# A change to a kernel

A Trainium2 kernel in Tile. Each change is traced through the code before it is run; then its result is given, and at the end why.

## The inputs

From the reference program:

~~~python
D_MODEL = 2048
BATCH = 1
SEQ = 512
DEPTH = 1
CHUNK = 64
PLE_DIM = 256
EPS = 1e-6
A_HEADS = 8
A_HEAD_DIM = 128
A_WIDTH = A_HEADS * A_HEAD_DIM
IDX_HEADS = 16
IDX_DIM = 64
TOPK_MAX = 256
R_HEADS = 8
R_KEY_DIM = 128
R_VAL_DIM = 128
R_WIDTH = R_HEADS * R_VAL_DIM
ROPE_BASE = 10000.0
N_BUCKETS = 32
MAX_DISTANCE = 128
SPLITS = (A_WIDTH, A_WIDTH, A_WIDTH, A_WIDTH,
          IDX_HEADS * IDX_DIM, IDX_DIM, IDX_HEADS,
          R_HEADS * R_KEY_DIM, R_HEADS * R_KEY_DIM,
          R_WIDTH, R_WIDTH,
          D_MODEL, D_MODEL)
IN_WIDTH = int(sum(SPLITS))
SPLIT_POINTS = tuple(int(s) for s in np.cumsum(SPLITS)[:-1])
kernel_name = 'hybrid_dsa_retention_gated_block'
_drawn_inputs = setup_inputs
def setup_inputs(seed: int = 0) -> dict:
    key = jax.random.key(seed)
    ks = jax.random.split(key, 14)
    f32 = jnp.float32
    x = jax.random.normal(ks[0], (BATCH, SEQ, D_MODEL), f32)
    p = jax.random.normal(ks[1], (DEPTH, BATCH, SEQ, PLE_DIM), f32)
    offsets = jax.random.randint(ks[2], (BATCH, 1), 0, 64) * CHUNK
    positions = (offsets + jnp.arange(SEQ)[None, :]).astype(jnp.int32)
    w_in = jax.random.normal(ks[3], (DEPTH, D_MODEL, IN_WIDTH), f32) * D_MODEL ** -0.5
    norm_gain = 1.0 + 0.02 * jax.random.normal(ks[4], (DEPTH, D_MODEL), f32)
    w_a_out = jax.random.normal(ks[5], (DEPTH, A_WIDTH, D_MODEL), f32) * A_WIDTH ** -0.5
    w_b_out = jax.random.normal(ks[6], (DEPTH, R_WIDTH, D_MODEL), f32) * R_WIDTH ** -0.5
    w_o = jax.random.normal(ks[7], (DEPTH, D_MODEL, D_MODEL), f32) * D_MODEL ** -0.5
    ret_gn_gain = 1.0 + 0.02 * jax.random.normal(ks[8], (DEPTH, R_WIDTH), f32)
    w_ple = jax.random.normal(ks[9], (DEPTH, PLE_DIM, D_MODEL), f32) * PLE_DIM ** -0.5
    w_ple_gate = jax.random.normal(ks[10], (DEPTH, D_MODEL, D_MODEL), f32) * D_MODEL ** -0.5
    rel_bias = 0.5 * jax.random.normal(ks[11], (N_BUCKETS, A_HEADS), f32)
    final_gain = 1.0 + 0.02 * jax.random.normal(ks[12], (D_MODEL,), f32)
    return {'x': x, 'p': p, 'positions': positions, 'w_in': w_in, 'norm_gain': norm_gain,
            'w_a_out': w_a_out, 'w_b_out': w_b_out, 'w_o': w_o, 'ret_gn_gain': ret_gn_gain,
            'w_ple': w_ple, 'w_ple_gate': w_ple_gate, 'rel_bias': rel_bias,
            'final_gain': final_gain}
def setup_inputs(seed=0):
    import zlib
    import numpy as np
    out = dict(_drawn_inputs(seed))
    spreads = {}
    factors = {'norm_gain': 4.383, 'ret_gn_gain': 8.0, 'rel_bias': 3.247, 'final_gain': 2.908}
    for name, (base, spread) in spreads.items():
        noise = np.random.default_rng([zlib.crc32(name.encode()), seed]).standard_normal(out[name].shape)
        drawn = base * np.exp(spread * noise) if base else spread * noise
        out[name] = __import__('jax').numpy.asarray(drawn.astype(out[name].dtype))
    for name, factor in factors.items():
        out[name] = (out[name] * factor).astype(out[name].dtype)
    return out
~~~

## The kernel

This version passes the check below. Parts that the changes do not touch are left out, as marked.

~~~python
import collections
import contextlib
import heapq
import math
import concourse.bass as bass
import concourse.tile as tile
from concourse import mybir
F32 = mybir.dt.float32
F32R = mybir.dt.float32r
BF = mybir.dt.bfloat16
I32 = mybir.dt.int32
AF = mybir.ActivationFunctionType
OP = mybir.AluOpType
L = 512
# ... lines 15 to 19 left out
NEG = -1e30
TOFF = [0, 128, 384, 768]
# ... lines 22 to 29 left out
def block_kernel(tc, xT, pT, posb, posq, w_in, w_v, w_ik, w_a, w_b, w_o, w_ple, w_gate,
                 w_gt, w_pt, fgb, tab, gains, cst, dec, out, out_a, out_b):
    nc = tc.nc
    pe, dve, act, pool, sp = nc.tensor, nc.vector, nc.scalar, nc.gpsimd, nc.sync
    with contextlib.ExitStack() as ctx:
        cp = ctx.enter_context(tc.tile_pool(name="consts", bufs=1))
        up = ctx.enter_context(tc.tile_pool(name="slots", bufs=U_BUFS))
        bp = ctx.enter_context(tc.tile_pool(name="big", bufs=BIG_BUFS))
        wp = ctx.enter_context(tc.tile_pool(name="weights", bufs=W_BUFS))
        sm = ctx.enter_context(tc.tile_pool(name="small", bufs=8))
        pp = ctx.enter_context(tc.tile_pool(name="psum", bufs=8, space=bass.MemoryType.PSUM))
        dp = ctx.enter_context(tc.tile_pool(name="dram", bufs=1, space=bass.MemoryType.DRAM))
        if MANUAL:
            ctx.enter_context(tc.manual_schedule())
        def U(name, dt=F32):
            return up.tile([128, L], dt, name=name, tag="u")
        def B(name, dt=F32):
            return bp.tile([128, 1280], dt, name=name, tag="b")
        def P(name):
            return pp.tile([128, L], F32, name=name, tag="p")
# ... lines 50 to 58 left out
        state = {"raw": 0, "split": 0, "rate": BG_RATE}
        in_raws = set()
        def raw(src, k0, nk, cols, plus=None):
            raws.append((src, k0, nk, cols, plus))
            return len(raws) - 1
        def block(src, chunks, cols=128):
            ids, k0 = [], 0
            for nk in chunks:
                ids.append(len(units))
                units.append((raw(src, k0, nk, cols), None, nk, cols))
                k0 += nk
            return ids
        def block_pair(s1, s2):
            b11, b12, b21, b22 = (s1, 0), (s2, 0), (s1, 8), (s2, 8)
            first = len(units)
            t = raw(*b12, 8, 128, b22)
            w11, w21, w22 = (raw(*b, 8, 128) for b in (b11, b21, b22))
            for r, plus in ((t, b11), (w11, b12), (w21, None), (w22, None), (t, w21), (t, None), (w11, None)):
                units.append((r, plus, 8, 128))
            return list(range(first, first + 7))
        def view(t, nk, cols):
            return t.rearrange("p a c -> p (a c)")[:, 0:nk * cols].rearrange("p (a c) -> p a c", c=cols)
        def add_block(r, b):
            src, k0 = b
            pool.dma_start(out=raw_tiles[r], in_=src[:, k0:k0 + 8, :], accum_op=OP.add)
        def load_to(n):
            need = max((u[0] for u in units[:n]), default=-1) + 1
            while state["raw"] < need:
                i = state["raw"]
                src, k0, nk, cols, plus = raws[i]
                if nk * cols <= L and i < 4:
                    t = U("wraw4").rearrange("p (a c) -> p a c", c=128)
                else:
                    t = wp.tile([128, 8, 128], F32, name="wraw", tag="wraw", bufs=RAW_BUFS)
                sp.dma_start(view(t, nk, cols), src[:, k0:k0 + nk, :])
                raw_tiles[i] = t
                if plus is not None:
                    add_block(i, plus)
                state["raw"] += 1
        def split_to(n):
            while state["split"] < min(n, len(units)):
                i = state["split"]
# ... lines 101 to 105 left out
                if i in in_raws:
                    t = wp.tile([128, 2, 512], F32R, name="whl", tag="wraw", bufs=RAW_BUFS)
                    h, l = t[:, 0:1], t[:, 1:2]
                elif nk * cols == L:
                    h, l = (U(n, F32R).rearrange("p (a c) -> p a c", c=cols) for n in ("wh4", "wl4"))
                else:
                    h, l = (view(wp.tile([128, 8, 128], F32R, name=n, tag=n), nk, cols) for n in ("wh", "wl"))
                act.activation(h, raw, AF.Copy)
                def rest(r=r, plus=plus, l=l, raw=raw, h=h):
                    if unfinished.pop(r, None) is None:
# ... lines 116 to 119 left out
                    elif plus is not None:
                        add_block(r, plus)
                unfinished[r] = rest
                later(1, rest)
                loaded[i] = (h, l)
                state["split"] += 1
        todo = collections.deque()
# ... lines 127 to 129 left out
        def later(n, f):
            if n <= 0:
                return f()
            tick[1] += 1
            heapq.heappush(soon, (tick[0] + n, tick[1], f))
        def step():
# ... lines 136 to 138 left out
            f = todo.popleft() if todo else None
            if f is not None:
# ... lines 141 to 143 left out
        def drain():
            while todo or soon:
                step()
        def ksteps(ids):
            return [(i, k) for i in ids for k in range(units[i][2])]
        def gemms(jobs, ahead=None, order=None, each=None):
            pss = [P(j[4]) for j in jobs]
            seqs = [ksteps(j[0]) for j in jobs]
            late = order is not None
            order = order or range(len(seqs[0]))
            for s in order:
                for ps, seq, (_, w, parts, c, _) in zip(pss, seqs, jobs):
                    i, k = seq[s]
                    if k == 0:
                        split_to(i + (ahead or AHEAD) - (late and s > 0))
# ... lines 159 to 162 left out
                    pe.matmul(o, h[:, k, w], a, start=(s == order[0]), stop=False)
                    pe.matmul(o, h[:, k, w], b, start=False, stop=False)
                    pe.matmul(o, l[:, k, w], a, start=False, stop=(s == order[-1]))
                    step()
                if each is not None:
                    each(s)
            return pss
        ALL = slice(0, L)
        def gemm(ids, parts, name, c=ALL, order=None):
# ... lines 172 to 182 stand in the diff
                f(t, x, y)
                done(t[:, LO], t[:, HI], i, c)
            def last():
                copy("e3", p)
                out(dve.tensor_sub, p, E["pv"], 1, HI)
                out(dve.tensor_add, r, E["e3"], 1, LO)
            after = {
                0: lambda: copy("pv", v),
                1: lambda: copy("e1", p),
                2: lambda: out(dve.tensor_sub, q, E["e1"], 0, LO),
                4: lambda: copy("e2", p),
                5: lambda: out(dve.tensor_sub, v, E["e2"], 0, HI),
                6: last,
            }
            banks = (v, p, q, r, p, v, p)
            runs = [(n, range(8), True) for n in range(7)]
            if late:
                runs[0:2] = [(n, range(7), False) for n in (0, 1)] + [(n, (7,), True) for n in (0, 1)]
            count = 0
            for n, ks, end in runs:
                i, o = ids[n], banks[n]
                if ks[0] == 0:
                    split_to(i + AHEAD - (late and n == 1))
                    load_to(i + AHEAD + LOADS)
                parts = (1, 0) if n in (4, 6) else (0, 1)
                for part in parts:
                    w, c = loaded[i][part], (ALL, LO)[part]
                    for k in ks:
                        pe.matmul(o[:, c], w[:, k], X[PRODUCTS[n]][k][:, c], start=(n < 4 and part == 0 and k == 0),
                                  stop=(part == parts[1] and k == 7), skip_group_check=True)
                        count += 1
                        if count % 2 == 0:
# ... lines 215 to 220 stand in the diff
            def parts(n, k, src, sign=1.0):
                t = U(name + n, F32R)
                act.activation(t[:, LO], src, AF.Copy, scale=sign)
                if sign > 0:
# ... lines 225 to 234 stand in the diff
                dve.tensor_sub(t2[:, LO], x[:, LO], x[:, HI])
                dve.tensor_sub(t1[:, LO], x[:, HI], y[:, HI])
                dve.tensor_sub(t1[:, HI], x[:, LO], t1[:, LO])
                dve.tensor_sub(t2[:, HI], y[:, LO], t1[:, HI])
            def one(k, i):
                if i == 0:
                    parts("a11", k, lo(k)[:, LO], -1.0)
                    parts("a12", k, hi(k)[:, LO])
                elif i == 1:
                    sums(k)
                    parts("s3", k, T[k][1][:, LO])
                elif i == 2:
                    parts("s1", k, T[k][0][:, LO])
                    parts("s2", k, T[k][0][:, HI])
                else:
                    parts("s4", k, T.pop(k)[1][:, HI])
                    parts("a22", k, hi(k)[:, HI])
            return X, one
        X_STEPS = 4
        K8 = (8, 8)
        col = lambda g, m: w_in[g + m]
        AQ, AK, AZ, IQ, RQ, RK, RZ, GA, GB = 0, 8, 16, 24, 32, 40, 48, 56, 72
        u_ik = block(w_ik, (2, 2, 4, 4, 4), 208)
        u_iq = [None] + [block(col(IQ, m), K8) for m in range(1, 8)]
        u_rv, u_av = ([block(w_v[i], (2,) * 8, 512) for i in g] for g in ((0, 1), (2, 3)))
        u_r, u_g = [], []
        for h in range(NH):
            u_r.append(block_pair(col(RQ, h), col(RK, h)))
            for n in (2 * h, 2 * h + 1):
                g, m = ((GB, 2 * n), (GA, 2 * n - 16))[n >= 8]
                u_g.append(block_pair(col(g, m), col(g, m + 1)))
        u_rz = [block_pair(col(RZ, m), col(RZ, m + 1)) for m in range(0, NH, 2)]
        u_qk = [block_pair(col(AQ, h), col(AK, h)) for h in range(NH)]
        u_az = [block_pair(col(AZ, h), col(AZ, h + 1)) for h in range(0, NH, 2)]
        u_wb = [block(w_b[m], (8,)) for m in range(16)]
        PAIRED = [m + 8 * i for m in range(8) for i in range(2)]
# ... lines 271 to 277 stand in the diff
        sp.dma_start(g_sb, gains)
        ng, fg, gn = g_sb[:, 0:16], g_sb[:, 16:32], g_sb[:, 32:40]
        xs = []
        for k in range(KT):
            if k in (1, 2, 4, 8, 12):
                load_to(state["raw"] + 1)
            if k < 10:
                t = U("xk")
                sp.dma_start(t, xT[:, k, :])
                xs.append(t)
            elif k % 2 == 0:
                t = B("xk2")
                sp.dma_start(t[:, 0:1024].rearrange("p (a c) -> p a c", a=2), xT[:, k:k + 2, :])
                xs += [t[:, 0:512], t[:, 512:1024]]
        cs = cp.tile([128, 130], F32, name="cs")
        ident, invf, halfpi = cs[:, 0:128], cs[:, 128:129], cs[:, 129:130]
# ... lines 294 to 312 stand in the diff
        wact = cp.tile([128, 16], F32, name="wact")
        act.activation(wact, mhalf, AF.Copy)
        ps_w = P("ps_warm")
        for i in range(WARM):
            pe.matmul(ps_w, warm[:, 0:128], warm, start=(i == 0), stop=(i == WARM - 1))
        def x_split(k):
            h = U("hh", F32R)
            l = U("hl", F32R)
            act.activation(h, xs[k], AF.Copy, scale=ng[:, k:k + 1])
            dve.scalar_tensor_tensor(l, xs[k], ng[:, k:k + 1], h.bitcast(F32), op0=OP.mult, op1=OP.subtract)
            hparts.append((h, l))
        def rstd_nat(name, ts=range(NT)):
            ps = P("ps_ms")
            for t in ts:
                pe.matmul(ps[:, t:t + 1], acc[0][:, tok(t)], ones[:, 0:1], start=True, stop=True)
            r = cp.tile([128, NT], F32, name=name)
# ... lines 329 to 332 left out
        def bcast(r, name, ts=range(NT)):
# ... lines 334 to 338 left out
            act.activation(o[:, c], ps[:, c], AF.Copy)
# ... lines 340 to 346 left out
        sp.dma_start(cs, cst)
        sp.dma_start(pos_i, posb)
        sp.dma_start(posq_i, posq)
        sp.dma_start(tb, tab)
        for k in range(2, KT):
            todo.append(lambda k=k: x_split(k))
            if k in (4, 5):
                todo.append(None)
            if k == 11:
                todo.extend([None] * 5)
        for k in range(KT):
            todo.extend([lambda k=k: rms_acc(xs[k], k), None])
        ps_ikw, ps_iq0 = gemms([(u_ik, slice(0, 80), hparts, ALL, "ps_ikw"),
                                (u_ik, slice(80, 208), hparts, slice(128, L), "ps_iq")], 2)
        def iq_split(ps):
            ta = U("ta", F32R)
            tz = U("tz", F32R)
            act.activation(ta[0:64, 128:], ps[0:64, 128:], AF.Copy)
            act.activation(tz[64:128, 128:], ps[64:128, 128:], AF.Copy)
# ... lines 366 to 368 left out
        R = {}
        kraw = U("kraw")
        act.activation(kraw[:80, :], ps_ikw[:80, :], AF.Copy)
        ix = iq_split(ps_iq0)
        def f_sum():
            dve.tensor_add(acc[0], acc[0], acc[1])
        def f_rnat():
            R["nat"] = rstd_nat("r_nat")
            acc[0] = acc[1] = None
            r2w = cp.tile([128, NT], F32, name="r2w")
            dve.tensor_mul(r2w, R["nat"], R["nat"])
            dve.tensor_scalar(r2w, r2w, 2.0 ** -5, None, op0=OP.mult)
            R["r2w"] = r2w
        wq = cp.tile([128, NT, 16], F32, name="wq")
        def f_keys1():
# ... lines 384 to 389 left out
            for t in range(NT):
                c = slice(128 * t, 128 * t + 64)
                dve.tensor_scalar(kn[:, c], ps[:, c], R["nat"][:, t:t + 1], None, op0=OP.mult)
                dve.tensor_scalar(wq[:, t, :], ps[:, 128 * t + 64:128 * t + 80], R["r2w"][:, t:t + 1], None,
# ... lines 394 to 399 left out
            R["k"] = kn, kmv, krs
        def f_keys2():
            kn, kmv, krs = R["k"]
# ... lines 403 to 408 left out
            R["kd"] = kd
        def f_keys3():
            ps = P("ps_kT")
            for t in range(NT):
                pe.transpose(ps[:, tok(t)], R["kd"][:, tok(t)], ident)
            ikh = U("ikh", F32R)
            ikl = U("ikl", F32R)
            act.activation(ikh, ps, AF.Copy)
            dve.tensor_sub(ikl, ps, ikh.bitcast(F32))
            R["ik"] = ikh, ikl
        relf = U("relf")
        thr = cp.tile([128, 128], F32, name="thr")
        d3 = cp.tile([128, 3, 32], BF, name="d3")
        def f_bcast():
            R["b"] = bcast(R["nat"], "r_b")[0]
        def f_pos():
            rel_i = U("rel_i", I32)
            pool.tensor_tensor(rel_i, pos_i, pos_i[:, 0:1].to_broadcast([128, L]), op=OP.subtract)
# ... lines 427 to 430 left out
            dl = cp.tile([128, 32], F32, name="dl")
# ... lines 432 to 436 left out
        def f_rope1():
# ... lines 438 to 443 left out
            R["ang"], R["kk"] = ang, kk
        def f_turns(i):
            ang = R["ang"]
            for c in (PI_A, PI_B, PI_C, PI_D)[2 * i:2 * i + 2]:
                dve.scalar_tensor_tensor(ang, R["kk"], -c, ang, op0=OP.mult, op1=OP.add)
            if i:
                dve.tensor_scalar(ang, ang, PI_CLAMP, -PI_CLAMP, op0=OP.min, op1=OP.max)
        def f_rope2():
            ang = R["ang"]
# ... lines 453 to 456 left out
            act.activation(ct, ang, AF.Sin, scale=-1.0, bias=halfpi)
            dve.tensor_scalar(st[0:64, :], st[0:64, :], -1.0, None, op0=OP.mult)
            R["ct"], R["st"] = ct, st
        N3 = [None] * 3
        todo.extend(N3 * 3 + [f_sum] + N3 * 3 + [f_rnat] + N3 * 3 + [f_bcast, None, f_keys1] + N3 * 3 + [f_keys2] + N3 * 2 + [f_keys3] + N3 * 2)
        later(80, f_pos)
        later(96, f_rope1)
        later(104, lambda: f_turns(0))
        later(112, lambda: f_turns(1))
        later(120, f_rope2)
        def index_score(n, lhsT, t):
            ikh, ikl = R["ik"]
# ... lines 469 to 473 left out
            rl = U("relu")
            act.activation(rl[:, :ln], ps[:, :ln], AF.Relu)
            if n == 0 and t == 1:
                R["isc"] = B("isc")
            a = R["isc"][:, IOFF[t]:IOFF[t] + ln]
            if n == 0:
                dve.tensor_scalar(a, rl[:, :ln], wq[:, t, n:n + 1], None, op0=OP.mult)
            else:
                dve.scalar_tensor_tensor(a, rl[:, :ln], wq[:, t, n:n + 1], a, op0=OP.mult, op1=OP.add)
        def index_tile(m, ix):
            todo.extend(N3)
            for s in range(2):
                for t in range(1, NT):
                    todo.append(lambda s=s, t=t: index_score(2 * m + s, ix[s], t))
        index_tile(0, ix)
# ... lines 489 to 496 stand in the diff
            dve.memset(mneg[:, 0:128], 0.0)
            dve.memset(mneg[0:64, 64:128], NEG)
        todo.append(f_masks)
        state["rate"] = BG_RATES[0]
        def topk_round(t, last):
            a = R["isc"][:, IOFF[t]:IOFF[t] + 128 * (t + 1)]
            m8 = S("m8", 8)
# ... lines 504 to 516 stand in the diff
            t, gs = b
            ln = 128 * (t + 1)
            if i == 0:
                bias_e[b] = bp.tile([128, 2560], BF, name="mk", tag="b")
            q = 4 * gs[i // 4] + i % 4
            dve.tensor_scalar(bias_e[b][:, ln * i:ln * i + ln], relf[:, :ln], thr[:, q:q + 1], None, op0=OP.is_ge)
        def bias_mm(b):
# ... lines 524 to 534 left out
        def bias_out(b, ps):
# ... lines 536 to 538 left out
            act.activation(e[:, :ln * len(gs)], ps[:, :ln * len(gs)], AF.Copy)
            for n, g in enumerate(gs):
                dst = bass.AP(tensor=scr.tensor, offset=scr.offset + 16 * (g % 8) * 1280 + TOFF[t],
                              ap=[[1280, 16], [128 * 1280, NH], [1, ln]])
                later(4 * n, lambda dst=dst, n=n: act.dma_start(dst, e[:, ln * n:ln * n + ln]))
# ... lines 544 to 546 left out
        hd = dp.tile([56, 128, L], F32, name="hd")
        x_at = {(n, k): hd[8 * i + k] for i, n in enumerate(PRODUCTS) for k in range(8)}
        xn = {}
        def xn_load(k):
            for i in (k, k + 8):
                xn[i] = U("xn")
                sp.dma_start(xn[i], xT[:, i, :])
        def xn_norm(k):
            for i in (k, k + 8):
                dve.scalar_tensor_tensor(xn[i], xn[i], ng[:, i:i + 1], R["b"], op0=OP.mult, op1=OP.mult)
        _, h_step = combos(lambda k: xn[k], lambda k: xn[k + 8], "h", lambda n, k: x_at[n, k])
        bg.append(lambda: xn_load(0))
        for k in range(8):
            if k < 7:
                bg.append(lambda k=k: xn_load(k + 1))
            bg.append(lambda k=k: xn_norm(k))
            bg.extend([lambda k=k, i=i: h_step(k, i) for i in range(X_STEPS)])
        for r in range(16):
            for t in range(1, NT):
                bg.append(lambda r=r, t=t: topk_round(t, r == 15))
        bg.append(mask_store)
        banks = [(t, tuple(range(8 * t + g, 8 * t + g + n))) for t, n in enumerate((4, 2, 1, 1)) for g in range(0, 8, n)]
        for n in range(0, len(banks), 2):
            two = banks[n:n + 2]
            bg.extend([lambda b=b, i=i: bias_mask(b, i) for b in two for i in range(4 * len(b[1]))])
            bg.append(lambda two=two: later(6, lambda: bias_banks(two)))
        def split(src, name, lag=0):
            h = U(name + "h", F32R)
            l = U(name + "l", F32R)
            later(lag, lambda: act.activation(h, src, AF.Copy))
            later(lag and lag + 1, lambda: dve.tensor_sub(l, src, h.bitcast(F32)))
            return h, l
# ... lines 579 to 582 left out
        def values(ids, name, each=lambda s: None):
            pss = [P("ps_vn") for _ in range(NT)]
            seq = ksteps(ids)
            for s, (i, k) in enumerate(seq):
# ... lines 587 to 596 left out
                each(s)
            return pss
        def normal(ps, name, t, dt=F32):
            v = U(name, dt)
            act.activation(v, ps, AF.Copy, scale=R["nat"][:, t:t + 1])
            return v
        yd, bd, zd, qd, kd = (dp.tile([NH, 128, L], F32, name=n) for n in ("yd", "bd", "zd", "qd", "kd"))
        vd = dp.tile([2, 7, 128, L], F32, name="vd")
        rd = dp.tile([2, NT, 128, L], F32, name="rd")
        def retention(h):
# ... lines 607 to 609 left out
            sp.dma_start(dect[:, 0:257], dec[:, h, :])
            sp.dma_start(rv.rearrange("p (t c) -> p t c", t=NT), rd[h // 4, :, :, hc].rearrange("t p c -> p t c"))
            ct, st = R["ct"], R["st"]
            E = {}
            def rotate(i, o):
                E[i] = o
                b = U("rb")
                act.activation(b[0:64, :], o[64:128, :], AF.Copy)
                act.activation(b[64:128, :], o[0:64, :], AF.Copy)
                later(3, lambda: dve.tensor_mul(o, o, ct))
                later(5, lambda: dve.tensor_mul(b, b, st))
                later(7, lambda: dve.tensor_add(o, o, b))
                if i:
                    for n, f in steps:
                        later(n, f)
# ... lines 625 to 637 left out
            def turn(src, n):
                ps = P("ps_t")
                for t in range(n):
                    pe.transpose(ps[:, tok(t)], src[:, tok(t)], ident)
                return ps[:, 0:128 * n]
            def keys(i):
                if i == 0:
                    E["pk"] = turn(E[1], 3)
                else:
                    E["kn"] = U("kn")
                    act.activation(E["kn"][:, 0:384], E["pk"], AF.Copy, scale=dect[:, 256:257])
            def states(i):
# ... lines 650 to 653 left out
                elif i == 1:
                    E["s"] = U("state")
                    act.activation(E["s"][:, 0:128], E["ps"][:, 0:128], AF.Copy)
# ... lines 657 to 679 left out
            def scale():
# ... lines 681 to 683 left out
                    dve.tensor_scalar(yn[:, tok(t)], E["py"][:, tok(t)], mv[:, 2 * t:2 * t + 1], rs[:, t:t + 1],
                                      op0=OP.subtract, op1=OP.mult)
# ... lines 686 to 725 left out
        def gate_pair(ids, finish):
            t = B("go")
            outs = [t[:, 0:512], t[:, 512:1024]]
            have = [0, 0]
            def done(c0, c1, i, q):
                o = outs[i]
                dve.tensor_add(o[:, q], c0, c1)
                have[i] += 1
                if have[i] == 2:
                    later(1, lambda: finish(i, o))
            gemm_pair(ids, Xh, done)
        def to(dst, func):
# ... lines 738 to 766 left out
        def attention_head(h):
# ... lines 768 to 771 left out
            def loads():
                for n, d in (("aq", qd), ("ak", kd)):
                    E[n] = U(n)
                    sp.dma_start(E[n], d[h])
                E["bm"] = B("bm")
                sp.dma_start(E["bm"], scr[h])
            def mask():
                pool.dma_start(out=E["bm"], in_=mnd, accum_op=OP.add)
            def values_load():
                if h % 4 == 0:
                    av[:] = [U("av", F32R) for _ in range(6)] + [U("av3")]
                    for i, t in enumerate(av):
                        sp.dma_start(t.bitcast(F32) if i < 6 else t, vd[h // 4, i])
                E["v"] = av[0:6:2], av[1:6:2], av[6]
            def parts(n):
                E[n + "s"] = split(E[n], n)
            def logits(t):
# ... lines 789 to 794 left out
                lg = E["bm"][:, TOFF[t]:TOFF[t] + ln]
                dve.tensor_tensor_reduce(out=lg, in0=ps[:, :ln], in1=lg, scale=1.0, scalar=-3e38,
                                         op0=OP.add, op1=OP.max, accum_out=mx[:, t:t + 1])
            def exps():
                nm = S("nm", 4)
                dve.tensor_scalar(nm, mx, -1.0, None, op0=OP.mult)
                for t in range(NT):
                    lg = E["bm"][:, TOFF[t]:TOFF[t] + 128 * (t + 1)]
                    act.activation(lg, lg, AF.Exp, bias=nm[:, t:t + 1], accum_out=sums[:, t:t + 1])
            def normalize():
                ri = S("ri", 4)
                dve.reciprocal(ri, sums)
                for t in range(NT):
                    lg = E["bm"][:, TOFF[t]:TOFF[t] + 128 * (t + 1)]
                    act.activation(lg, lg, AF.Copy, scale=ri[:, t:t + 1])
            def turn(i):
# ... lines 811 to 813 left out
                for n, (j, t) in enumerate(js):
                    pe.transpose(ps[:, tok(n)], E["bm"][:, TOFF[t] + 128 * j:TOFF[t] + 128 * j + 128], ident)
            def high(i):
                if i == 0:
                    E["p"] = B("pth", F32R), B("ptl", F32R)
                n = (512, 384, 256)[i]
                act.activation(E["p"][0][:, JOFF[i]:JOFF[i] + n], E["pt", i][:, 0:n], AF.Copy)
                if i == 1:
                    E["p3"] = U("p3")
                    act.activation(E["p3"][:, 0:128], E["pt", i][:, 384:512], AF.Copy)
# ... lines 824 to 829 left out
            def outs(n):
# ... lines 831 to 833 left out
                for i in range(3 * n, min(3 * n + 3, len(seq))):
# ... lines 835 to 837 left out
                    else:
                        pe.matmul(po[:, 128 * j:], E["v"][a][j][:, hc], E["p"][b][:, JOFF[j]:JOFF[j] + L - 128 * j],
                                  start=(i == 0), stop=(i == len(seq) - 1))
                if n == 3:
                    E["oT"] = U("oT")
                    act.activation(E["oT"], po, AF.Copy)
            def gate(i):
                if i == 0:
                    E["z"] = U("z")
                    sp.dma_start(E["z"], zd[h])
                elif i == 1:
                    dve.tensor_mul(E["z"], E["z"], E["oT"])
                else:
                    aparts.append(split(E["z"], "a"))
            steps = [(-18, loads), (-8, mask), (-5, lambda: parts("aq")), (-4, lambda: parts("ak")), (4, values_load)]
            steps += [(n, lambda t=t: logits(t)) for t, n in enumerate((6, 7, 8, 9))]
            steps += [(10, exps), (13, normalize), (15, lambda: gate(0))]
            steps += [(19, lambda i=i: turn(i)) for i in range(3)]
            steps += [(n, lambda i=i: high(i)) for i, n in enumerate((20, 20, 21))]
            steps += [(n, lambda i=i: low(i)) for i, n in enumerate((21, 21, 22))]
            steps += [(n, lambda i=i: outs(i)) for i, n in enumerate((25, 25, 27, 27))]
# ... lines 859 to 861 left out
        def b_load(h):
            t = U("bk")
            sp.dma_start(t, bd[h])
            later(25, lambda: bparts.append(split(t, "b", 1)))
        for n in range(NH // 2):
            if n == NH // 2 - 1:
                while bg:
                    bg.popleft()()
                for h in range(NH):
                    later(4 + 3 * h, lambda h=h: b_load(h))
                heads = [attention_head(h) for h in range(NH)]
                later(38, heads[0].pop(0)[1])
            gate_pair(u_az[n], to(zd[2 * n:2 * n + 2], AF.Silu))
        gates = collections.deque()
        def gate_load(m):
            if m < 16:
                gates.append(U("sg"))
                sp.dma_start(gates[-1], sgb[m])
        gate_load(0)
        gate_load(1)
        for h in range(NH):
            for n, f in heads[h]:
                later(max(n + HEAD * h + 10, 0), f)
        def project_b(m):
            gate_load(m + 2)
            pw = gemm(u_wb[m], bparts, "ps_w")
            s = gates.popleft()
            dve.tensor_mul(s, pw, s)
            later(4, lambda: sp.dma_start(mbs[m], s))
# ... lines 891 to 893 left out
        Xm, x_step = combos(lambda k: merged[k], lambda k: merged[k + 8], "m")
        for m in PAIRED:
            t = B("sm")
            s, o = t[:, 0:512], t[:, 512:1024]
            sp.dma_start(s, sga[m])
            sp.dma_start(o, mbs[m])
            merged[m] = o
            pw = gemm(u_wa[m], aparts, "ps_w")
            dve.tensor_mul(s, pw, s)
            dve.tensor_add(o, o, s)
            if m >= 8:
                todo.extend([lambda k=m - 8, i=i: x_step(k, i) for i in (1, 0, 2, 3)])
# ... lines 906 to 935 stand in the diff
            if m % 4 == 0:
                split_to(i + AHEAD)
                load_to(i + AHEAD + LOADS)
            h, l = loaded[i]
            ps = P("ps_pw")
            for k in range(2):
                a, b = pparts[k]
                w = 2 * (m % 4) + k
                pe.matmul(ps, h[:, w], a, start=(k == 0), stop=False)
                pe.matmul(ps, h[:, w], b, start=False, stop=False)
                pe.matmul(ps, l[:, w], a, start=False, stop=(k == 1))
                step()
# ... lines 948 to 981 stand in the diff
        def b_rms():
            ps = P("ps_mb")
            pe.matmul(ps[:, 0:1], acc[0][:, C3], ones[:, 0:1], start=True, stop=True)
            dve.tensor_scalar(r3[:, 2:3], ps[:, 0:1], 1.0 / D, EPS, op0=OP.mult, op1=OP.add)
        def turn_r():
            ps = P("ps_rn")
# ... lines 988 to 995 stand in the diff
                if k == 0:
                    split_to(i + AHEAD)
                    load_to(i + AHEAD + LOADS)
                h, l = loaded[i]
                c = C3 if natural else A
                a, b = parts[s][0][:, c], parts[s][1][:, c]
                first, last = s == 0, s == len(seq) - 1
                for ps, j in zip(pss, ms):
# ... lines 1004 to 1007 left out
                    else:
                        pe.matmul(ps[:, A], h[:, k, tok(j)], a, start=first, stop=False)
                        pe.matmul(ps[:, A], h[:, k, tok(j)], b, start=False, stop=False)
                        pe.matmul(ps[:, A], l[:, k, tok(j)], a, start=False, stop=last)
                    step()
        pgs = [P("ps_pg") for _ in range(4)]
        wide(u_t[0], rparts, pgs, range(4), False)
        sg = [U("sg") for _ in range(4)]
        for j in range(4):
            act.activation(sg[j][:, A], pgs[j][:, A], AF.Sigmoid)
        for j in range(4):
            pw = P("ps_pw")
            wide(u_t[1], pparts, [pw], [j], False)
            y = ys[MF + j]
            dve.tensor_mul(sg[j][:, A], pw[:, A], sg[j][:, A])
            (pool if j % 2 else dve).tensor_add(y[:, A], y[:, A], sg[j][:, A])
            act.activation(sg[j][:, A], y[:, A], AF.Square)
        for j in range(4):
            dve.tensor_add(acc[0][:, A], acc[0][:, A], sg[j][:, A])
            y = ys[MF + j]
            act.activation(y[:, A], y[:, A], AF.Copy, scale=fg[:, MF + j:MF + j + 1])
        F = {}
        def a_rms():
            F["ra"] = rstd_nat("ra", range(3))
        def a_bc():
            F["ba"] = bcast(F["ra"], "ba", range(3))
# ... lines 1034 to 1040 stand in the diff
                o = out[:, m - 1:m + 1, A] if m < MF else out_a[:, m - MF - 1:m - MF + 1, :]
                sp.dma_start(o, t[:, :, A])
        todo.extend([None] * 5 + [a_rms] + [None] * 3 + [a_bc])
        todo.extend([lambda m=m: (a_out(m), a_out(m + 1)) for m in range(0, 16, 2)])
        pg, pw = P("ps_tg"), P("ps_tw")
        wide(u_t[0], rparts, [pg], [0], True)
        s = U("sg")
        act.activation(s, pg, AF.Sigmoid)
        wide(u_t[1], pparts, [pw], [0], True)
        drain()
        sq = U("sq")
        for i in range(2):
            c = slice(256 * i, 256 * i + 256)
            dve.tensor_mul(s[:, c], pw[:, c], s[:, c])
            dve.tensor_add(s[:, c], s[:, c], rn[:, c])
            act.activation(sq[:, c], s[:, c], AF.Square, accum_out=r3[:, i:i + 1])
# ... lines 1057 to 1059 left out
        rl = cp.tile([128, 1], F32, name="rl")
        pool.tensor_tensor(rl, e, mhalf[:, 0:1], op=OP.pow)
        dve.tensor_mul(s, s, fgn)
        bb = [P("ps_b3") for _ in range(2)]
        for b in bb:
            pe.matmul(b[:, 0:128], rl.to_broadcast([128, 128]), ident, start=True, stop=True)
        act.activation(s, s, AF.Copy, scale=rl)
        sp.dma_start(out_b, s)
        b3 = U("b3")
        act.activation(b3[:, 0:128], bb[0][:, 0:128], AF.Copy)
        for q in range(MF // 4):
            o = U("yo")
            for i in range(4):
                m = 4 * q + i
                if i == 3:
                    pool.tensor_mul(o[:, tok(i)], ys[m][:, C3], b3[:, 0:128])
                else:
# ... lines 1077 to 1086 stand in the diff
BG_RATE = 4
BG_RATES = (2, 20, 9)
HEAD = 13
WARM = 10
MANUAL = True
THR = [None, -90, -63, -45, -31, -22, -15, -11, -7, -6, -5, -4, -3, -2, -1, 0,
       1, 2, 3, 4, 5, 6, 7, 8, 12, 16, 23, 32, 46, 64, 91]
ROW = [15, 14, 13, 12, 11, 10, 9, 8, 7, 6, 5, 4, 3, 2, 1, 0,
       17, 18, 19, 20, 21, 22, 23, 24, 25, 26, 27, 28, 29, 30, 31]
def _layout(x, p, positions, w_in, norm_gain, w_a_out, w_b_out, w_o, ret_gn_gain,
# ... lines 1097 to 1099 left out
    def tiles(w, c=128):
# ... lines 1101 to 1106 left out
    o["xT"] = np.ascontiguousarray(np.asarray(x)[0].T.reshape(KT, 128, L).transpose(1, 0, 2))
    o["pT"] = np.ascontiguousarray(np.asarray(p)[0, 0].T.reshape(2, 128, L).transpose(1, 0, 2))
    pos = np.asarray(positions)[0]
    o["posb"] = np.ascontiguousarray(np.broadcast_to(pos[None, :], (128, L)))
# ... lines 1111 to 1121 left out
    o["w_gate"] = tiles(np.asarray(w_ple_gate)[0])
    o["w_gt"] = tiles(np.asarray(w_ple_gate)[0][:, 1536:], 512)
    o["w_pt"] = tiles(np.asarray(w_ple)[0][:, 1536:], 512)
    o["fgb"] = np.ascontiguousarray(np.broadcast_to(np.asarray(final_gain)[None, 1536:], (128, 512)))
# ... lines 1126 to 1151 left out
OUTS = {"y": (128, MF, L), "ya": (128, 16 - MF, 384), "yb": (128, 512)}
# ... lines 1153 to 1158 left out
def kernel(**inputs):
# ... lines 1160 to 1164 left out
    args = [nc.dram_tensor(n, a.shape, mybir.dt.from_np(a.dtype), kind="ExternalInput").ap()
            for n, a in arrays.items()]
    for n, shape in OUTS.items():
        args.append(nc.dram_tensor(n, shape, F32, kind="ExternalOutput").ap())
# ... lines 1169 to 1172 left out
~~~

## The check

Each version is built for the chip and then run in the instruction-level simulator with its race detector on. The run must end, and the outputs must be finite and agree with the reference within bounds. A version can fail by a data race, a semaphore race, a deadlock, NaN or inf, wrong values, a read of memory that it has not written, or a refusal by the build. The simulator fills memory that was never written with NaN and refuses most reads of bytes that still belong to an earlier tile. Tile gives a tile its slot at its first write; tiles of one tag take their slots in the order in which the code first writes them, while other ready work may be reordered; a deadlock over slots is found when the kernel is built. The race detector takes semaphore waits and drains, with what follows from them, as order. Queue order serves between TensorE's matmuls and transposes, except in the row-tile case below; on another engine it does not order a compute instruction's write after an earlier compute instruction's read, whatever the distance. It also counts as data races, when nothing orders them, two engines on one PSUM bank and 32-partition quadrant, reads included; two matmuls from different row tiles of one tiling mode into one bank and quadrant; and two Pool instructions in which different Q7 cores both read or both write the same 16 partitions, the cores being counted from each operand's start partition. A wait on an engine's compute instruction covers its earlier compute instructions. Most reads of SBUF or PSUM bytes last written under another tensor's name are refused, padding included.

## Change 1, to the kernel above

~~~diff
--- before.py
+++ after.py
@@ -172,11 +172,17 @@
             return gemms([(ids, slice(0, 128), parts, c, name)], order=order)[0]
         LO, HI = slice(0, 256), slice(256, 512)
         PRODUCTS = ("s3", "a11", "a12", "s4", "s2", "a22", "s1")
-        def gemm_pair(ids, X, done, late=False):
+        def gemm_pair(ids, X, done, late=False, each=None, e_raw=False):
             p, v, q, r = (P("ps_" + n) for n in ("p", "v", "q", "r"))
             E = {}
             def copy(n, src):
-                E[n] = U(n)
+                if not e_raw:
+                    E[n] = U(n)
+                else:
+                    j = ("pv", "e1", "e2", "e3").index(n)
+                    if j % 2 == 0:
+                        E["t", j // 2] = wp.tile([128, 2, 512], F32, name="e", tag="wraw", bufs=RAW_BUFS)
+                    E[n] = E["t", j // 2][:, j % 2, :]
                 act.activation(E[n], src, AF.Copy)
             def out(f, x, y, i, c):
                 t = U("e_t")
@@ -215,6 +221,8 @@
                             step()
                 if end and n in after:
                     after[n]()
+                if end and each is not None:
+                    each(n)
         def combos(lo, hi, name, keep=None):
             X = {n: [None] * 8 for n in PRODUCTS}
             T = {}
@@ -225,10 +233,11 @@
                     dve.tensor_sub(t[:, HI], src, t[:, LO].bitcast(F32))
                 else:
                     dve.scalar_tensor_tensor(t[:, HI], src, sign, t[:, LO].bitcast(F32), op0=OP.mult, op1=OP.subtract)
-                if keep is None:
+                to = keep and keep(n, k)
+                if to is None:
                     X[n][k] = t
                 else:
-                    later(6, lambda: sp.dma_start(keep(n, k), t.bitcast(F32)))
+                    later(6, lambda: sp.dma_start(to, t.bitcast(F32)))
             def sums(k):
                 x, y = lo(k), hi(k)
                 t1, t2 = T[k] = U("t1"), U("t2")
@@ -271,7 +280,7 @@
         u_wa = {m: block(w_a[m], (8,)) for m in PAIRED}
         u_d = [block_pair(w_o[m], w_o[m + 8]) for m in range(8)]
         u_p = [block(w_ple[:, 8 * q:8 * q + 8], (8,)) for q in range(MF // 4)]
-        u_e = [block(w_gate[m], K8) for m in range(MF)]
+        u_e = [block_pair(w_gate[m], w_gate[m + 1]) for m in range(0, MF, 2)]
         u_t = block(w_gt[0], (2,) * 3 + (1,) * 10, 512), block(w_pt[0], (1, 1), 512)
         in_raws.update(u_t[0][3:3 + IN_RAWS])
         g_sb = cp.tile([128, 40], F32, name="g_sb")
@@ -294,19 +303,23 @@
         pos_i = U("pos_i", I32)
         posq_i = cp.tile([128, 128], I32, name="posq_i")
         tb = cp.tile([128, 65], F32, name="tb")
-        ones = cp.tile([128, 128], F32, name="ones")
+        ones = cp.tile([128, 16], F32, name="ones")
         dve.memset(ones, 1.0)
         mhalf = cp.tile([128, 16], F32, name="mhalf")
         dve.memset(mhalf, -0.5)
         hparts = []
         acc = [None, None]
+        acc_b = [None]
         def rms_acc(src, k, c=ALL):
-            sq = U("sq")
-            act.activation(sq[:, c], src, AF.Square)
             i = k % 2
             if acc[i] is None:
-                acc[i] = sq
+                if i == 0 or acc_b[0] is None:
+                    acc_b[0] = B("acc")
+                acc[i] = acc_b[0][:, L * i:L * i + L]
+                act.activation(acc[i][:, c], src, AF.Square)
             else:
+                sq = U("sq")
+                act.activation(sq[:, c], src, AF.Square)
                 (pool, dve)[i].tensor_add(acc[i][:, c], acc[i][:, c], sq[:, c])
         warm = U("warm", BF)
         dve.memset(warm, 0.0)
@@ -489,8 +502,9 @@
         for m in range(1, 8):
             ix = iq_split(gemm(u_iq[m], hparts, "ps_iq", slice(128, L)))
             index_tile(m, ix)
-        mneg = cp.tile([128, 1280], BF, name="mneg")
         def f_masks():
+            R["mneg"] = bp.tile([128, 2560], BF, name="mneg", tag="b")
+            mneg = R["mneg"]
             for t in range(1, NT):
                 o = IOFF[t] + 128 * t + 64
                 dve.memset(R["isc"][0:64, o:o + 64], -3.2e38)
@@ -504,13 +518,13 @@
             dve.max(m8, a)
             dve.match_replace(out=a, in_to_replace=m8, in_values=a, imm_value=-3.39e38)
             if last:
-                dve.tensor_scalar(mneg[:, TOFF[t]:TOFF[t] + 128 * (t + 1)], a, -3.3e38, NEG,
+                dve.tensor_scalar(R["mneg"][:, TOFF[t]:TOFF[t] + 128 * (t + 1)], a, -3.3e38, NEG,
                                   op0=OP.is_gt, op1=OP.mult)
         scr = dp.tile([NH, 128, 1280], F32, name="scr")
         mnd = dp.tile([128, 1280], F32, name="mnd")
         def mask_store():
             t = B("mf")
-            dve.tensor_copy(t, mneg)
+            dve.tensor_copy(t, R["mneg"][:, 0:1280])
             later(20, lambda: sp.dma_start(mnd, t))
         bias_e = {}
         def bias_mask(b, i):
@@ -906,30 +920,50 @@
         rt = {}
         rparts = [None] * 16
         pparts = []
-        def r_split(m):
-            rparts[m] = split(rt[m], "r", 1)
+        rr = dp.tile([16, 128, L], F32, name="rr")
+        rq = dp.tile([7 * R_KEPT, 128, L], F32, name="rq")
+        r_at = {(n, k): rq[R_KEPT * i + k] for i, n in enumerate(PRODUCTS) for k in range(R_KEPT)}
+        Xr, r_step = combos(lambda k: rt[k], lambda k: rt[k + 8], "r", lambda n, k: r_at.get((n, k)))
+        def r_store(m):
+            for i in (m, m + 8):
+                sp.dma_start(rr[i], rt[i])
+        def r_parts(k, gap):
+            for i in (1, 0, 2, 3):
+                todo.append(lambda i=i: r_step(k, i))
+                todo.extend([None] * gap)
+        def r_load(n, k):
+            Xr[n][k] = U("r" + n, F32R)
+            sp.dma_start(Xr[n][k].bitcast(F32), r_at[n, k])
+        def r_loads(n):
+            for k in range(R_KEPT):
+                later((9, 24, 40)[max(n - 4, 0)] + k, lambda k=k: r_load(PRODUCTS[n], k))
+        def p_load(k):
+            t = U("pk")
+            sp.dma_start(t, pT[:, k, :])
+            later(18, lambda: pparts.append(split(t, "p", 1)))
         for m in range(8):
-            if m < 5:
-                x2 = B("x2")
-                xc = x2[:, 0:512], x2[:, 512:1024]
-            else:
-                xc = U("x1"), U("x2")
+            x2 = B("x2")
+            xc = x2[:, 0:512], x2[:, 512:1024]
             for i in range(2):
                 sp.dma_start(xc[i], xT[:, m + 8 * i, :])
                 rt[m + 8 * i] = xc[i]
             def done(c0, c1, i, q, xc=xc):
                 dve.tensor_add(xc[i][:, q], xc[i][:, q], c0)
                 dve.tensor_add(xc[i][:, q], xc[i][:, q], c1)
+            if m:
+                todo.extend([None] * 4)
+                if m <= R_KEPT:
+                    r_parts(m - 1, 6)
+                todo.append(lambda m=m: r_store(m - 1))
             if m == 7:
-                todo.extend([None] * 24)
                 for k in range(2):
-                    t = U("pk")
-                    sp.dma_start(t, pT[:, k, :])
-                    todo.append(lambda t=t: pparts.append(split(t, "p", 1)))
-                todo.extend([None] * 20)
-            gemm_pair(u_d[m], Xm, done, late=(m == 0))
-        R_ORDER = [k + 8 * i for i in range(2) for k in range(7)] + [7, 15]
-        todo.extend([lambda k=k: r_split(k) for k in R_ORDER])
+                    later(26 + k, lambda k=k: p_load(k))
+                later(30, lambda: r_parts(6, 2))
+            gemm_pair(u_d[m], Xm, done, late=(m == 0), each=r_loads if m == 7 else None)
+        todo.extend([None] * 3)
+        r_parts(7, 0)
+        todo.append(lambda: r_store(7))
+        r_parts(5, 0)
         pws = []
         for m in range(MF):
             i = u_p[m // 4][0]
@@ -948,34 +982,60 @@
             t = U("pw")
             act.activation(t, ps, AF.Copy)
             pws.append(t)
-        ys = []
+        ys = {}
         A, C3 = slice(0, 384), slice(384, 512)
-        rn, fgn = U("rn"), U("fgn")
-        sp.dma_start(fgn, fgb)
         ypair = {}
-        def residual(m):
-            if m < 6:
-                y = U("y")
+        def finish_y(m, s, r):
+            if m < Y_APART:
+                y = pws[m]
             else:
                 if m % 2 == 0:
                     ypair[m // 2] = B("y2")
                 y = ypair[m // 2][:, L * (m % 2):L * (m % 2) + L]
-            h, l = rparts[m]
-            pool.tensor_add(y, h.bitcast(F32), l.bitcast(F32))
-            ys.append(y)
-        def finish_y(m, s, pw, c):
-            y = ys[m]
-            dve.tensor_mul(s[:, c], pw[:, c], s[:, c])
-            dve.tensor_add(y[:, c], y[:, c], s[:, c])
-            rms_acc(y[:, c], m, c)
-            act.activation(y[:, c], y[:, c], AF.Copy, scale=fg[:, m:m + 1])
-        for m in range(MF):
-            pw = pws[m]
-            pg = gemm(u_e[m], rparts, "ps_pg", order=R_ORDER if m == 0 else None)
-            s = U("sg")
-            act.activation(s, pg, AF.Sigmoid)
-            residual(m)
-            finish_y(m, s, pw, ALL)
+            dve.tensor_mul(y, pws[m], s)
+            pool.tensor_add(y, y, r)
+            later(4, lambda: rms_acc(y, m))
+            later(5, lambda: act.activation(y, y, AF.Copy, scale=fg[:, m:m + 1]))
+            ys[m] = y
+        def r_again(k, big):
+            t = B("rl") if big else None
+            src = (t[:, 0:L], t[:, L:2 * L]) if big else (U("rl"), U("rl"))
+            for i in range(2):
+                sp.dma_start(src[i], rr[k + i])
+            return src
+        def r_split(m, src):
+            rparts[m] = split(src, "r", 1)
+        def r_back(m):
+            if m < MF:
+                src = r_again(m, False)
+            else:
+                ypair[m // 2] = t = B("y2")
+                src = t[:, 0:L], t[:, L:2 * L]
+                for i in range(2):
+                    sp.dma_start(src[i], rr[m + i])
+                ys[m], ys[m + 1] = src
+            for i in range(2):
+                later(R_BACK + 4 * i, lambda i=i: r_split(m + i, src[i]))
+        for n in range(MF // 2):
+            t = B("go")
+            outs = t[:, 0:512], t[:, 512:1024]
+            rl = {}
+            have = [0, 0]
+            def done(c0, c1, i, q, n=n, outs=outs, rl=rl, have=have):
+                o = outs[i]
+                dve.tensor_add(o[:, q], c0, c1)
+                have[i] += 1
+                if have[i] == 2:
+                    later(1, lambda: act.activation(o, o, AF.Sigmoid))
+                    later(2, lambda: finish_y(2 * n + i, o, rl["r"][i]))
+            later(20, lambda n=n, rl=rl: rl.update(r=r_again(2 * n, True)))
+            if n == MF // 2 - 1:
+                for j in range(8):
+                    later(R_BACK_AT[j], lambda j=j: r_back(2 * j))
+            gemm_pair(u_e[n], Xr, done, e_raw=True)
+        pparts.clear()
+        for k in range(2):
+            later(12 + k, lambda k=k: p_load(k))
         r3 = cp.tile([128, 3], F32, name="r3")
         def b_sum():
             dve.tensor_add(acc[0], acc[0], acc[1])
@@ -988,8 +1048,9 @@
             for j in range(4):
                 pe.transpose(ps[:, tok(j)], ys[MF + j][:, C3], ident)
             act.activation(rn, ps, AF.Copy)
-        todo.extend([lambda j=j: residual(MF + j) for j in range(4)])
-        todo.extend([None] * 6 + [b_sum] + [None] * 5 + [b_rms, None, None, turn_r])
+        rn, fgn = U("rn"), U("fgn")
+        sp.dma_start(fgn, fgb)
+        todo.extend([None] * 24 + [b_sum] + [None] * 5 + [b_rms, None, None, turn_r])
         def wide(ids, parts, pss, ms, natural):
             seq = ksteps(ids)
             for s, (i, k) in enumerate(seq):
@@ -1034,7 +1095,7 @@
         def a_out(m):
             e, b = (pool, F["ba"][0]) if m in (0, 3, 6, 9, 12) else (dve, F["ba"][1])
             e.tensor_mul(ys[m][:, A], ys[m][:, A], b[:, A])
-            if m < 6:
+            if m < Y_APART:
                 sp.dma_start(out[:, m, A], ys[m][:, A])
             elif m % 2:
                 t = ypair[m // 2][:, 0:2 * L].rearrange("p (a c) -> p a c", a=2)
@@ -1077,10 +1138,14 @@
                     dve.tensor_mul(o[:, tok(i)], ys[m][:, C3], bb[1][:, 0:128])
             sp.dma_start(out[:, 4 * q:4 * q + 4, C3], o.rearrange("p (a c) -> p a c", a=4))
 MF = 12
-U_BUFS = 68
+U_BUFS = 70
 BIG_BUFS = 5
 W_BUFS = 3
 RAW_BUFS = 7
+R_KEPT = 5
+R_BACK = 16
+R_BACK_AT = [9 + 7 * j for j in range(6)] + [62, 66]
+Y_APART = 8
 IN_RAWS = 2
 AHEAD = 3
 LOADS = 5
~~~

### Trace

1. The hunks, in order.
- `gemm_pair`: adds `each` and `e_raw`. With `e_raw`, pv/e1 and e2/e3 become halves of two [128,2,512] F32 tiles of tag "wraw" (7 slots).
- `each(n)` runs after every finished run.
- `combos.parts`: `keep` may return None per (n,k); that tile then stays in a "u" slot.
- `u_e`: 6 `block_pair`s instead of 12 blocks.
- `ones` shrinks to [128,16]. `acc[0]` and `acc[1]` become halves of one "b" tile. `mneg` moves into a "b" slot, BF [128,2560].
- The `u_d` loop: `x2` is always a "b" tile. The residual goes to DRAM `rr`. Products for k<5 go to DRAM `rq` and are reloaded; k=5,6,7 stay on chip. `p_load` is deferred.
- Gate loop: `gemm_pair(u_e[n], Xr, ..., e_raw=True)` with "b" tiles go, rl, y2. `r_back` reloads `rr` and rebuilds `rparts`. `pparts` is cleared and reloaded. `rn` and `fgn` move down.
- `a_out` threshold goes from 6 to `Y_APART`=8. `U_BUFS` goes from 68 to 70.

2. SBUF. Added: 2×2048 = 4096 B. Removed from consts: `ones` 512−64 = 448 B and `mneg` 2560 B, 3008 B together. Net growth is about 1088 B. `mneg` is 2560×2 = 5120 B, equal to a B tile of 1280×4, and "e" is 4096 B, equal to "wraw", so no tag grows. Visible pools: u 143360, b 25600, wraw 28672, wh and wl 24576, sum 222208 B of 229376. Consts and `sm` are partly left out, so the total cannot be formed. The growth is small against the gap.

3. `ones`. The printed readers are `ones[:, 0:1]` in `rstd_nat` and `b_rms`, both inside 16 columns. The body of `bcast` is left out.

4. First RMS pass. `rms_acc(xs[0],0)` takes `B("acc")` and writes columns 0:512; k=1 writes 512:1024 of the same tile. `f_sum` reads both halves, each fully written. The three `xk2` tiles (k=10,12,14) plus acc hold 4 of 5 "b" slots. `isc` arrives after `f_rnat`, when those four are finished.

5. `mneg`. `f_masks` memsets 0:128, and `topk_round` writes 128:384, 384:768 and 768:1280. `mask_store` reads `[:, 0:1280]`, exactly that range; the unwritten tail stays unread. Line 496, above the first memset, lies in unchanged code. Slots: isc and mneg stay live through top-k, mf joins at the end, and go tiles pass through, which leaves 2 spare of 5.

6. Ticks. A pair issues 7×16 = 112 matmuls, one `step()` per two: 56 ticks, with run n ending at tick 8(n+1). `done` fires at 24 (i=0 LO), 48 (i=0 HI) and 56 (i=1 both).

7. `u_d` loop, m=1..5. The todo gets 4 + 4×7 + 1 = 33 entries, consumed within 56 ticks. `r_step(m-1)` and `r_store(m-1)` therefore read `rt` after pair m−1 finished its adds. The store of k=4 to `rq` is issued early in m=5. At m=6, only `r_store(5)` runs; products of k=5 wait for `r_parts(5, 0)` at the end, so `x2` of m=5 stays live. At m=7, the live "b" tiles are x2 of 5, 6 and 7. Earlier `sm` tiles are read only by `x_step`, which ends during m=0. The count stays within 5.

8. Reloads. `each(n)` at m=7 queues loads at 8+9+k for n=0, through 40+9+k for n=4, then 48+24+k = 72..76 and 56+40+k = 96..100. The `pws` loop steps 2×12 = 24 ticks, so gate pair 0 starts at tick 80.
Does a matmul meet `Xr[n][k]` as None? Product 5 ("a22") is needed at 80+40 and product 6 ("s1") at 80+48; both loads come earlier.
After tick 56 the todo holds 3 + 4 + 1 + 4 = 12 entries, consumed by about tick 68. `r_parts(6,2)` at tick 30 takes 12 ticks. All 56 tiles exist before 80. `rq` is written and read under one name, index `5*i+k` ≤ 34.

9. `pparts` for `pws`. `p_load` runs at 26 and 27 and the split at 44 and 45, before tick 56. `pparts.clear()` is followed by loads at +12 and +13 and appends at +30 and +31. `wide(u_t[0])` steps 4×16 = 64 ticks before `u_t[1]` reads `pparts`.

10. "u" slots at gate pair 0. Xr 56 + pws 12 = 68; `pparts` has its last reader in the `pws` loop. `e_t` and `sq` are short-lived and fit the 2 left. E tiles live in "wraw". Around tick 72..80: 48 + k loads of Xr, about 10 pws and 4 pparts, below 70. During m=7, Xm products are released run by run (8 per run) while 5 loads follow 9 ticks later: 56 Xm + pparts 4 + E tiles + 7 for k=6, less the released ones. The count is tight but falls as runs end.

11. "b" slots in the gate loop. acc is held from n=0. For n<4, y stays in `pws[m]`, so the set is acc, go(n), rl(n), with go(n−1) and rl(n−1) finishing at +2: at most 5.
- n=4 adds ypair[4], first written at tick 50.
- n=5: go(5) is first written at 24 and rl(5) at 20, after go(4) and rl(4) die at +2. ypair[5] comes at 50, giving acc, y4, y5, go, rl = 5.
- `R_BACK_AT` 62 and 66 place ypair[6] and ypair[7] after `finish_y(11)` at 58 frees go and rl, which makes 5 again. The late constants close this.

12. "u" slots at n=5. pws 0..7 persist as y (8), pws 10 and 11 stay live, and Xr starts at 56: 66. Run 0 frees 8 at tick 8. `r_back` loads 2 at 9, 16, … 44, and the splits add 4 per pair 16 ticks later. Release is 8 per 8 ticks against at most 6 per 7, so no cycle appears.

13. `rparts` timing. `wide` reads step s at tick 56+4s. The split of m=10 runs at 60 and of m=11 at 64. m=12 and 13 run at 78 and 82, m=14 and 15 at 82 and 86, against needs at 104 and later. All are set in time. `turn_r` runs at about 56+24+10 = 90, after `ys[14]` is set at 66. `b_sum` at about 81 follows `rms_acc(11)` at 62. acc was reset in `f_rnat`; i=0 takes a fresh tile at m=0 (tick 54), before m=1.

14. "wraw". Two E tiles per pair share 7 slots with raw loads. E0's last reader is `last` at tick 56, and E1's likewise. A raw write waiting on E0's slot belongs to a unit at most AHEAD+LOADS = 8 ahead, and a pair has 4 raws per 7 units, so about 5 raws + 2 E = 7. Such a load serves a later pair.

15. Values and engines. `pool.tensor_add(y, y, r)` uses SBUF only, on the same partitions. y = pw·sigmoid + r matches the old form, and `r_again(2n)` pairs `rr[2n+i]` with output i. `a_out` uses `ypair` only for m≥8, and ypair 4..7 exist. `ys[12..15]` come from `rr`, whose last store is at about tick 64 of the earlier phase. The PSUM copies inside `gemm_pair` keep their old engine and banks.

16. No certain fault was found. The riskiest point is slot exhaustion found at build: "b" at n=5, closed by `R_BACK_AT = ... + [62, 66]`, and "u" at 68 of 70, closed by `e_raw=True`. Space is the second risk. The forecast is a pass.

Verdict before the run: it passes the check (chance of passing: 62 in 100).

### Result

The version passed the check.

## Why change 1 passed

A near version deadlocked:

~~~text
DeadlockException: Deadlock detected!
Tile sg_16954 (needed by I-16958, InstActivation from kernel.py::1073) is waiting for a slot of tag 'u' of pool 'slots' (bufs=70); all of that tag's slots are held by fgn_16630, ph_16797, ph_16802, pl_16798, pl_16803, pw_15233, pw_15251, pw_15272, pw_15289, pw_15318, pw_15339, pw_15348, pw_15359, pw_15377, pw_15390, pw_15399, pw_15408, rh_16477, rh_16490, rh_16504, rh_16522, rh_16536, rh_16556, rh_16570, rh_16592, rh_16607, rh_16644, rh_16664, rh_16684, rh_16702, rh_16722, rh_16740, rh_16756, rl_16478, rl_16491, rl_16505, rl_16523, rl_16537, rl_16557, rl_16571, rl_16593, rl_16608, rl_16645, rl [cut]
[cut]
~~~

From that version to this one:

~~~diff
--- before.py
+++ after.py
@@ -987,6 +987,11 @@
         ypair = {}
         def finish_y(m, s, r):
-            y = pws[m]
-            dve.tensor_mul(y, y, s)
+            if m < Y_APART:
+                y = pws[m]
+            else:
+                if m % 2 == 0:
+                    ypair[m // 2] = B("y2")
+                y = ypair[m // 2][:, L * (m % 2):L * (m % 2) + L]
+            dve.tensor_mul(y, pws[m], s)
             pool.tensor_add(y, y, r)
             later(4, lambda: rms_acc(y, m))
@@ -1091,9 +1096,10 @@
             e, b = (pool, F["ba"][0]) if m in (0, 3, 6, 9, 12) else (dve, F["ba"][1])
             e.tensor_mul(ys[m][:, A], ys[m][:, A], b[:, A])
-            if m < MF:
+            if m < Y_APART:
                 sp.dma_start(out[:, m, A], ys[m][:, A])
             elif m % 2:
                 t = ypair[m // 2][:, 0:2 * L].rearrange("p (a c) -> p a c", a=2)
-                sp.dma_start(out_a[:, m - MF - 1:m - MF + 1, :], t[:, :, A])
+                o = out[:, m - 1:m + 1, A] if m < MF else out_a[:, m - MF - 1:m - MF + 1, :]
+                sp.dma_start(o, t[:, :, A])
         todo.extend([None] * 5 + [a_rms] + [None] * 3 + [a_bc])
         todo.extend([lambda m=m: (a_out(m), a_out(m + 1)) for m in range(0, 16, 2)])
@@ -1139,5 +1145,6 @@
 R_KEPT = 5
 R_BACK = 16
-R_BACK_AT = [9 + 7 * j for j in range(8)]
+R_BACK_AT = [9 + 7 * j for j in range(6)] + [62, 66]
+Y_APART = 8
 IN_RAWS = 2
 AHEAD = 3
~~~

The tightest place is tag "u" at the end of the kernel, at `sg = [U("sg") for _ in range(4)]` after `wide(u_t[0], rparts, pgs, range(4), False)`. The change makes the y results live in `pws[m]`, which are "u" tiles. Their last readers, `a_out` and the final C3 multiplies, come after the sigmoids. All 32 `rparts` tiles stay live as well, because `wide(u_t[0], rparts, [pg], [0], True)` reads them again later.

In the near version `finish_y` used `y = pws[m]` for every m. The message shows the effect: `sg_16954` waits for a "u" slot while twelve `pw_` tiles, sixteen `rh_` tiles, the `rl_` tiles, four `ph_`/`pl_` tiles and `fgn_16630` hold slots. The list is cut, but the code gives the rest: 12 `pw`, 32 `rparts`, 4 `pparts`, `fgn` and `rn` make 50. Eight units of `u_t[0]` (the ten with `nk * cols == L`, less the two in `in_raws`) and both units of `u_t[1]` hold 20 `wh4`/`wl4` tiles that later `wide` calls read, which makes 70. The rule comes from the message and Tile's allocation: a first write needs a free slot, and a build deadlocks when every holder is released only after it. That deadlock gives no program.

`if m < Y_APART` with `Y_APART = 8` moves y for m = 8..11 into `B("y2")`, so `dve.tensor_mul(y, pws[m], s)` is the last read of those four `pw` tiles, which leaves 66 held and exactly four slots for the four `sg`. The move fills tag "b"; `[62, 66]` likely keeps ypair[6] and ypair[7] behind the release of go and rl (not run separately).

The trace in hindsight. The pass was forecast without checking the tightest place: no step counted "u" at the four `sg` tiles, where `Y_APART = 8` decides. Steps 10 to 12 carried the forecast and close the earlier slot risks.

Step 2's sums are right, but its limit is unsupported: it measures against "229376"; the Trainium skill page "SBUF — State Buffer" leaves about 208 KiB, 212992 B, after the descriptor scratch. Its 222208 exceeds that, yet the version was built, so the limit in force is not among the printed lines and "the gap" was never established.

Step 8 is false in "All 56 tiles exist before 80": by its own count the five "s1" reloads come at 96..100, so 51 exist at 80; they still precede their use at 80+48. Step 10's "48 + k" should be 46 + k (21 kept on chip and 25 reloaded), which does not change its conclusion. Left-out `step` lines govern all tick counts. Steps 3, 5 and 14 rested on left-out lines. The result settles space and "wraw".

To carry over. When a change keeps results in the tiles of a shared tag instead of fresh ones, count that tag's live tiles at every later allocation up to those results' last reader, including the kernel's tail.
